# A change to a kernel

A Trainium2 kernel in raw Bass. Each change is traced through the code before it is run; then its result is given, and at the end why.

## The inputs

From the reference program:

~~~python
D_MODEL = 2048
BATCH = 1
SEQ = 256
DEPTH = 1
HEAD_DIM = 128
D_MIX = D_MODEL
POOL_WIDTH = D_MIX // 4
N_POOL_GROUPS = 4
POOL_GROUP_DIM = POOL_WIDTH // N_POOL_GROUPS
POOL_WINDOWS = (2, 4, 8, 16)
ATTN_WIDTH = D_MIX // 2
N_ATTN_HEADS = ATTN_WIDTH // HEAD_DIM
LRU_WIDTH = D_MIX - POOL_WIDTH - ATTN_WIDTH
N_LRU_BLOCKS = 4
LRU_BLOCK_DIM = LRU_WIDTH // N_LRU_BLOCKS
LRU_CONV_WIDTH = 4
LRU_C = 8.0
D_FF = ((8 * D_MODEL // 3 + 255) // 256) * 256
FFN_CONV_WIDTH = 3
Q_BLOCK = 128
N_IN = POOL_WIDTH + 3 * ATTN_WIDTH + N_ATTN_HEADS + 2 * LRU_WIDTH
EPS = 1e-6
DEPTH_2 = 2
CHUNK = 64
N_MEM = 256
N_BRANCH = 4
BRANCH_WIDTH = D_MODEL // 4
N_HEADS = BRANCH_WIDTH // HEAD_DIM
IDX_HEADS = 8
IDX_DIM = 64
TOPK_MAX = 256
ROPE_BASE = 10000.0
W = BRANCH_WIDTH
SPLIT_SIZES = (W, W, W, W, IDX_HEADS * IDX_DIM, IDX_DIM, IDX_HEADS,
               W, W, W, W,
               W, W, W, W,
               W, W,
               N_BRANCH * D_MODEL)
def setup_inputs(seed=0):
    out = dict(first_inputs(seed))
    for name, value in second_inputs(seed + 1).items():
        if name != "x":
            out[name + "_2"] = value
    return out
def setup_inputs(seed=0):
    import zlib
    import numpy as np
    out = dict(_drawn_inputs(seed))
    spreads = {}
    factors = {'lru_conv_b': 4.928,
     'lru_ba': 23.192,
     'lru_bi': 8.0,
     'ffn_conv_b': 7.256,
     'qk_norm_g_2': 8.0,
     'ret_norm_g_2': 5.935,
     'hgrn_norm_g_2': 5.833}
    for name, (base, spread) in spreads.items():
        noise = np.random.default_rng([zlib.crc32(name.encode()), seed]).standard_normal(out[name].shape)
        drawn = base * np.exp(spread * noise) if base else spread * noise
        out[name] = jnp.asarray(drawn.astype(out[name].dtype))
    for name, factor in factors.items():
        out[name] = (out[name] * factor).astype(out[name].dtype)
    return out
~~~

## The kernel

This version passes the check below. Parts that the changes do not touch are left out, as marked.

~~~python
import itertools
from contextlib import ExitStack
import numpy as np
import concourse.bass as bass
from concourse import mybir
F32 = mybir.dt.float32
F32R = mybir.dt.float32r
ALU = mybir.AluOpType
ACT = mybir.ActivationFunctionType
AX = mybir.AxisListType
P = 128
S = 256
# ... lines 13 to 15 left out
NW = 512
# ... lines 17 to 151 left out
class Steps:
    def __init__(self, eng, sem):
        self.eng, self.sem, self.base, self.count, self.outer = eng, sem, 0, 0, []
    def __call__(self, ins):
        ins.then_inc(self.sem, 1)
        self.count += 1
    def settle(self):
        self.eng.wait_ge(self.sem, self.base + self.count)
# ... lines 160 to 167 left out
def build(nc, t):
    with ExitStack() as ctx:
        def sb(name, shape, dt=F32):
            return ctx.enter_context(nc.sbuf_tensor(name, shape, dt))
        def sem(name):
# ... lines 173 to 177 left out
        w_hi = sb("w_hi", [P, RING, KC, NW], F32R)
# ... lines 179 to 195 left out
        pm_all = ctx.enter_context(nc.psum_tensor("pm", [P, 4, NW], F32))
        pm = [pm_all[:, b, :] for b in range(4)]
# ... lines 198 to 274 left out
        Zv = [slot(11, TB, NW), slot(5, TB, NW)]
        S1 = [slot(9, NH, TB, S), slot(6, NH, TB, S)]
        PT1 = [slot((0, 2)[h // 2], 2, TB, S)[:, h % 2, :, :] for h in range(NH)]
        o1 = slot(10, TB, NW)
        y_pool, y_b0, y_lru = slot(8, 4, S), slot(11, 4, S), slot(3, 4, S)
        gate_1 = slot(1, D)
        o_tmp = slot(10, TB, NW)
        mem_f1 = slot(4, KD, S)
        xn_2 = slot(8, TB, D)
        hf_2 = slot(4, KD, S)
        sq_2 = [slot(0, TB, NW), slot(3, TB, NW)]
        con1 = con[:, 2 * P:2 * P + NCON1]
        causal = con1[:, 0:TB * S].rearrange("p (a s) -> p a s", a=TB)
        pool_w = mv[:, 1, 0, :].rearrange("p (g d) -> p g d", g=4)
        F_row = mv[:, 1, 1, 0:S]
        F_parts = mv_r[:, 1, 1, S:2 * S]
        c_parts = [w[0:1, 2:4, :, :].rearrange("p r c n -> p (r c n)") for w in (w_hi, w_lo)]
        c_ones = mv_r[0:1, 1, 1, 0:P]
        F_pick = small_r[:, 0:NH * 2]
        gate_rows = [mv[0:KD, 1, 0, 0:P], con[0:KD, 2 * P:3 * P]]
        gates = [nc.dram_tensor(f"gate_rows{h}", (1, D), F32, kind="Internal").ap() for h in range(2)]
        zf, logf = view(24, S)[0:8, :], view(25, S)[0:8, :]
        wf_hi, wf_lo = view_r(8, KD, 8), view_r(8.5, KD, 8)
        F_t = sc[:, 240:256].rearrange("p (a h) -> p a h", a=TB)
        b_f = sc[0:8, 288:289]
        w_f = small_w[:, 0:KD * 8].rearrange("p (k n) -> p k n", n=8)
        lru_w = small_w[:, KD * 8:KD * 8 + 2 * 4 * P].rearrange("p (g b n) -> p g b n", g=2, b=4)
        gate_b = view(0, D)
        F_acc = view(8, NB, TB, NW)
        fg_rows = view(24, D)
        sw_hi = view_r(52, KD, SMALL)
        sw_lo = view_r(57, KD, SMALL)
        smallT = view(62, S)
        g_tok = view(24, TB, NW)
        u_tok = view(28, TB, NW)
        g_cv = view(32, 4, S)
        a_f = view(36, 4, S)
        aT_hi = view_r(40, 4, S)
        aT_lo = view_r(44, 4, S)
        aT2_hi = view_r(48, 4, S)
        aT2_lo = view_r(52, 4, S)
        junk = view(36, TB, D)
        U = view(0, 5, TB, NW)
        QK2 = view(20, 2, NH, S)
        PT2 = view(20, NH, TB, S)
        qiT = view(20, 4, S)
        kiT = view(24, S)
        score = view(28, TB, S)
        ki2 = view(30, TB, P)
        small_u = view(31, TB, SMALL)
        br_f = view(32, 4, S)
        m_tmp = view(32, TB, NW)
        rel = view(36, IDX_HEADS, TB, S)
        sg = view(36, NB, TB, NW)
        merged = view(52, TB, D)
        yT_hi = view_r(68, 4, S)
        yT_lo = view_r(72, 4, S)
        mT_hi = view_r(0, KD, S)
        mT_lo = view_r(16, KD, S)
        rows_b = view(28, 2, TB, NW)
        rope_t = view(16, TB, NW)
        PT_b = view(28, NH, TB, S)
        T = [view(0, NH, S), view(16, NH, S), view(20, NH, S), view(24, NH, S)]
        spans = (view(10, NH * S // 4), view(8, NH * S // 2))
        A_c = view(28, NH, TB, S)
        sq_c = view(0, NH * S)
        PT_m = view(24, NH, TB, S)
        def sections_as_scores(kb):
            return view(kb, NH, TB, S)
        vec_in, con_in, late_in, cons1_in, mem1_in, band_in, fw_in, lw_in = map(
            sem, ("vec_in", "con_in", "late_in", "cons1_in", "mem1_in", "band_in", "fw_in", "lw_in"))
        x_in = [sem(f"x_in{tb}") for tb in range(TB)]
        mem_in = [sem(f"mem_in{i}") for i in range(4)]
        ada_in = {i: sem(f"ada_in{i}") for i in sorted({load[0] for n in range(len(BLOCKS)) for load in ada_loads(n)})}
        raw_in = [sem(f"raw_in{i}") for i in range(RING)]
        ffn_ada_in = {i: sem(f"ffn_ada_in{i}") for i in range(14, 19)}
        front_in = [sem(f"front_in{i}") for i in range(RAW_DEEP)]
        out_stored, out_half, last_ready = map(sem, ("out_stored", "out_half", "last_ready"))
        hi_done, lo_done, tile_used = map(sem, ("hi_done", "lo_done", "tile_used"))
        evac_act, evac_dve = map(sem, ("evac_act", "evac_dve"))
# ... lines 355 to 361 stand in the diff
        ssq_done, var_done, std_done = map(sem, ("ssq_done", "var_done", "std_done"))
        rows_ready, rowsT_ps, hf_done, hT_ready = map(sem, ("rows_ready", "rowsT_ps", "hf_done", "hT_ready"))
        hss_done, hstd_done, hn_ready, mem_ss, spl_done = map(
            sem, ("hss_done", "hstd_done", "hn_ready", "mem_ss", "spl_done"))
        T_ps, T_sb = map(sem, ("T_ps", "T_sb"))
        logit_ps, max_done, exp_done, P_T_ps, P_T_sb, o_ps = map(
            sem, ("logit_ps", "max_done", "exp_done", "P_T_ps", "P_T_sb", "o_ps"))
        silu_done, y_ready, y_T_ps, y_T_sb, y_split = map(
            sem, ("silu_done", "y_ready", "y_T_ps", "y_T_sb", "y_split"))
        gate_sb, gate_out, gate_in, F_split = map(sem, ("gate_sb", "gate_out", "gate_in", "F_split"))
        lam_in, lam_out = map(sem, ("lam_in", "lam_out"))
        zf_ps, zf_in, zf_out, F_ready, F_ps, F_sb, wf_hi_done, wf_ready = map(
            sem, ("zf_ps", "zf_in", "zf_out", "F_ready", "F_ps", "F_sb", "wf_hi_done", "wf_ready"))
        pool_ps, pool_sb = map(sem, ("pool_ps", "pool_sb"))
        lru_ps, lru_act, lru_dve = map(sem, ("lru_ps", "lru_act", "lru_dve"))
        ff_ps, ff_tap, ff_conv, ff_silu, aT_ready = map(
            sem, ("ff_ps", "ff_tap", "ff_conv", "ff_silu", "aT_ready"))
        small_ps, small_sb, idx_ps, idx_sb, rel_ps, rel_sb, rel_used = map(
            sem, ("small_ps", "small_sb", "idx_ps", "idx_sb", "rel_ps", "rel_sb", "rel_used"))
        rope_done, ret_ps, ret_sb = map(sem, ("rope_done", "ret_ps", "ret_sb"))
        K_ready, A_ps, A_sb = map(sem, ("K_ready", "A_ps", "A_sb"))
        merged_ready, mT_ps, mT_hi_done, mT_ready = map(
            sem, ("merged_ready", "mT_ps", "mT_hi_done", "mT_ready"))
        xb_ready, xT_ps, xT_hi_done, hk_ready, rs_ready, fg_in, x_normed = map(
            sem, ("xb_ready", "xT_ps", "xT_hi_done", "hk_ready", "rs_ready", "fg_in", "x_normed"))
        sw_hi_done, sw_ready, smallT_sb = map(sem, ("sw_hi_done", "sw_ready", "smallT_sb"))
        block = ctx.enter_context(nc.Block())
        END_A, END_B, END_C, END_M = range(1, 5)
        PER_END = 4
        A_FF, A_L, A_PER = 13, 13 + 2 * NFF, IN2 + 16
        V_OUT, V_FF, V_L, V_PER = 2, 2 + NB, 2 + NB + NB * NFF, 16 + NB
        HN0, HN = 2, 4
        P_MEM0, P_MIX, P_Y, P_MEM1, P_FF = 0, 4, 12, 20, 28
        FRONT_SSQ = TB + TB * NB
        LATE = ((52, 3, 5), (57, 5, 8), (65, 7, 9), (74, 3, 11), (85, 17, 28), (113, 1, 1), (117, 2, 3), (120, 4, 9), (134, 6, 12))
        WEIGH_FEEDS = [8, 8, 11, 11, 11, 13, 15, 17, 20, 20, 22, 23, 26, 26, 27, 30, 31, 32, 33, 35, 37, 37, 38, 40,
                       42, 42, 43, 45, 46, 47, 48, 50]
        assert len(WEIGH_FEEDS) == EARLY
        WEIGH_FEEDS += [at + span * i // count for at, count, span in LATE for i in range(count)]
        assert len(WEIGH_FEEDS) == M_GATE2
        SCALED = 6
        def turn_after(feed):
            return next((g for g in range(FT) if RAW_BEFORE[g] is not None and RAW_BEFORE[g] >= feed), None)
        TURN_OF = {0: 7, 1: 9, 2: 9, 3: 13, 5: 15, 6: 16, 7: 15, 8: 20, 9: 20, 14: 29, 15: 30}
        CHUNK_TURNS = {}
        BY_SP = 0
        for _n in range(len(BLOCKS)):
            if _n in TURN_OF:
                _turn = TURN_OF[_n]
            else:
                _last = ada_before(_n)
                _turn = turn_after(WEIGH_FEEDS[_last]) if _last < M_GATE2 else None
                if _turn is not None and 18 in ada_slots(_n):
                    _turn = max(_turn, turn_after(RAW_DEEP_TO - 1))
            if _turn is None:
                break
            CHUNK_TURNS.setdefault(_turn, []).append(_n)
            BY_SP = _n + 1
        X_TURN = turn_after(WEIGH_FEEDS[X_LEFT - 1])
        def front_bank(u, tb=slice(None)):
            b = BANK[FRONT[u]]
            return pg[b][:, tb, :] if b < 2 else pm_all[:, (2, 0)[b - 2]:(4, 2)[b - 2], :][:, tb, :]
        AT0, AT = 2, 2
        @block.sync
        def _(sp):
            def tile(g):
                sp.dma_start(raw_at(g), t["w"][g]).then_inc(front_in[RAW_PLACE[g]], 16)
            def memory(p):
                sp.dma_start(mem_f[:, 4 * p:4 * p + 4, :], t["mem_T"][:, 4 * p:4 * p + 4, :]).then_inc(mem_in[p], 16)
            def rows(tb):
                sp.dma_start(x[:, tb, :], t["x"][:, tb, :]).then_inc(x_in[tb], 16)
            for g in range(FT):
                if RAW_BEFORE[g] is not None:
                    sp.wait_ge(lo_done, RAW_BEFORE[g] + 1)
                if g == 0:
                    memory(0)
                tile(g)
                if g in (1, 3, 5):
                    memory((g + 1) // 2)
                for n in CHUNK_TURNS.get(g, ()):
# ... lines 442 to 509 left out
        def _(act):
# ... lines 511 to 584 left out
            def upto(t):
                nonlocal fed
                while fed < t:
                    g = fed
                    act.wait_ge(front_in[RAW_PLACE[g]] if g < FT else raw_in[g % RING], 16 * (RAW_TURN[g] if g < FT else 1))
                    if g >= RING:
                        act.wait_ge(tile_used, g - RING + 1)
                    act.activation(w_hi[:, g % RING, :, :].rearrange("p c n -> p (c n)"), raw_at(g),
                                   ACT.Copy).then_inc(hi_done, 1)
                    u = front_takes.get(g)
                    if u is not None:
                        act.wait_ge(tile_used, F_END[u])
                        name = FRONT[u]
                        if name == "x":
                            for b in range(4):
                                i = act.activation(X_[:, b, :], front_bank(u)[:, b // 2, b % 2 * S:(b % 2 + 1) * S],
                                                   ACT.Identity, bias=V("conv_b")[:, b:b + 1],
                                                   scale=V("conv_w")[:, 4 * b + 3:4 * b + 4])
                            i.then_inc(evac_act, 1)
                        else:
                            act.activation(flat(front_dest[name]), flat(front_bank(u)), ACT.Copy,
                                           scale=SCALE if name in ("q0", "q1") else 1.0).then_inc(evac_act, 1)
                    for l in range(LAYERS):
                        tb = g - F_END[FRONT.index(f"mk{l}")] - RING
                        if 0 <= tb < TB:
                            mem_head_squares(l, tb)
                    refill_at(g)
                    fed += 1
            def modulated(p, rows, first):
                n = first + 4 * p
                for c in range(2):
                    k = 2 * p + c
                    act.activation(hT_hi[:, k, :], rows[:, k, :], ACT.Identity, bias=mod[:, n + 2 + c:n + 3 + c],
                                   scale=mod[:, n + c:n + c + 1])
                for c in range(2):
                    k = 2 * p + c
                    i = act.activation(rows[:, k, :], rows[:, k, :], ACT.Identity, bias=mod[:, n + 2 + c:n + 3 + c],
                                       scale=mod[:, n + c:n + c + 1])
                i.then_inc(hT_hi_done, 1)
            def rows_T(occ, q, banks, dest, first=None):
                act.wait_ge(rowsT_ps, occ * GT + q + 1)
                for c in range(KC):
                    k = q * KC + c
                    src = pm[q % banks][:, c * S:(c + 1) * S]
                    if first is None:
                        i = act.activation(dest[:, k, :], src, ACT.Copy)
                    else:
                        n = first + 4 * q + c
                        i = act.activation(dest[:, k, :], src, ACT.Identity, bias=mod[:, n + 2:n + 3],
                                           scale=mod[:, n:n + 1])
                i.then_inc(hf_done, 1)
            def attn_at(t, occ, S_, PT):
                def exp(h):
                    act.wait_ge(max_done, occ * NH + h + 1)
                    for tb in range(TB):
                        i = act.activation(S_[:, h, tb, :], S_[:, h, tb, :], ACT.Exp,
                                           bias=nmax[:, 2 * h + tb:2 * h + tb + 1],
                                           accum_out=psum_of[:, 2 * h + tb:2 * h + tb + 1])
                    i.then_inc(exp_done, 1)
                def probs(h):
                    act.wait_ge(P_T_ps, occ * NH + h + 1)
                    act.activation(flat(PT[h]), pm[h][:, :], ACT.Copy).then_inc(P_T_sb, 1)
                upto(t)
                exp(0)
                upto(t + 1)
                exp(1)
                upto(t + 2)
                exp(2)
                upto(t + 3)
                exp(3)
                probs(0)
                upto(t + 4)
                probs(1)
                upto(t + 5)
                probs(2)
                upto(t + 6)
                probs(3)
            def gate_row(h):
                act.wait_ge(gate_T, h + 1)
                act.activation(gate_rows[h], pm[0][0:KD, 0:P], ACT.Copy).then_inc(gate_sb, 1)
            def memory_high(p):
                act.wait_ge(mem_in[p], 16)
                act.activation(flat(hT_hi[:, 4 * p:4 * p + 4, :]), flat(mem_f[:, 4 * p:4 * p + 4, :]), ACT.Copy
                               ).then_inc(hT_hi_done, 1)
            def c_silu():
                for n in range(NB):
                    act.wait_ge(c_ps, n + 1)
                    i = act.activation(flat(c_rows)[:, n * NW:(n + 1) * NW], pm[n][:, :], ACT.Silu)
                i.then_inc(c_ready, 1)
            def refill_mixed(s):
                act.wait_ge(tile_used, 2 * GT + s + 1)
                act.wait_ge(mod_taken, s + 1)
                modulated(s, hf_1, 0)
            act.dma_start(flat(c_rows)[0:1, :], t["c"].partition_broadcast(1)).then_inc(c_in, 16)
            act.dma_start(con[:, 0:2 * P], t["con"][:, 0:2 * P]).then_inc(con_in, 16)
            act.dma_start(vec[:, :], t["vec"]).then_inc(vec_in, 16)
            act.wait_ge(c_in, 16)
            act.activation(c_parts[0], flat(c_rows)[0:1, :], ACT.Copy).then_inc(c_hi_done, 1)
# ... lines 683 to 690 stand in the diff
            upto(5)
            act.wait_ge(x_in[1], 16)
            squares(1, x, sq_1)
            row_std(0)
            upto(6)
            memory_high(3)
            rows_T(0, 0, 3, hf_1)
            upto(10)
            rows_T(0, 1, 3, hf_1)
            upto(12)
            rows_T(0, 2, 3, hf_1)
            upto(15)
            head_std(0, 8)
            rows_T(0, 3, 3, hf_1)
            upto(20)
            rows_T(0, 4, 3, hf_1)
            upto(21)
            rows_T(0, 5, 3, hf_1)
            upto(23)
            refill_mixed(0)
            head_std(1, 8)
            upto(24)
            refill_mixed(1)
            upto(25)
            rows_T(0, 6, 3, hf_1)
            upto(27)
            rows_T(0, 7, 3, hf_1)
            heads_T(0, (2, 3), mk_T[:, 0, :, :], scale=V("mk_g")[:, 0:1])
            heads_T(2, (0, 1), mk_T[:, 1, :, :], scale=V("mk_g")[:, 1:2])
            upto(31)
            refill_mixed(2)
            upto(34)
            refill_mixed(3)
            upto(40)
            refill_mixed(4)
            upto(44)
            refill_mixed(5)
            upto(48)
            refill_mixed(6)
            upto(50)
            act.wait_ge(fw_in, 32)
            act.activation(flat(wf_hi), flat(w_f), ACT.Copy).then_inc(wf_hi_done, 1)
            upto(53)
            refill_mixed(7)
            upto(61)
            act.wait_ge(lam_in, 1)
            act.activation(t8[:, 4:12], t8[:, 4:12], ACT.Exp).then_inc(lam_out, 1)
            act.activation(spl[:, 0:4], spl[:, 4:8], ACT.Exp).then_inc(lam_out, 1)
            act.wait_ge(lam_out, 2)
            act.activation(spl[:, 0:4], spl[:, 0:4], ACT.Ln, bias=1.0).then_inc(lam_out, 1)
            upto(62)
            act.wait_ge(zf_in, 1)
            act.activation(logf, logf, ACT.Exp).then_inc(zf_out, 1)
            act.wait_ge(zf_out, 1)
            act.activation(logf, logf, ACT.Ln, bias=1.0).then_inc(zf_out, 1)
            upto(64)
            for q in range(2):
                act.wait_ge(pool_ps, q + 1)
                act.activation(flat(pool_d[:, 2 * q:2 * q + 2, :]), pm[2 + q][:, :],
                               ACT.Copy).then_inc(pool_sb, 1)
            def gate(n, dst, bias):
                act.wait_ge(lru_ps, n + 1)
                for b in range(4):
                    i = act.activation(dst[:, b, :], pm[b // 2][:, (b % 2) * S:(b % 2 + 1) * S],
                                       ACT.Sigmoid, bias=V(bias)[:, b:b + 1])
                i.then_inc(lru_act, 1)
            upto(66)
            gate(0, GR, "ba")
            upto(68)
            for q in range(2):
                act.wait_ge(pool_ps, q + 3)
                for c in range(2):
                    g = 2 * q + c
                    i = act.activation(y_pool[:, g, :], pm[2 + q][:, c * S:(c + 1) * S], ACT.Copy,
                                       scale=V("pool_scale")[:, g:g + 1])
                i.then_inc(pool_sb, 1)
            upto(70)
            gate(1, GI, "bi")
            act.wait_ge(lru_act, 1)
            act.wait_ge(F_ready, 1)
# ... lines 771 to 901 left out
                def upto(t):
                    nonlocal fed
                    while fed < t:
                        if l < LAYERS - 1 or fed < LTILES:
                            split((tile0 + fed) // GT, (fed % GT,))
                        use = TAKES.get(fed)
                        fed += 1
                        if use is not None:
                            take_use(use)
# ... lines 911 to 1041 left out
        def _(pe):
# ... lines 1043 to 1090 left out
                for tb in range(TB):
                    for h in range(NH):
                        blocks = range(tb + 1) if causal_ else range(TB)
                        for sb_ in blocks:
                            i = pe.matmul(pm[tb][:, h * P:(h + 1) * P], PT[h][:, sb_, tb * P:(tb + 1) * P],
                                          v[:, sb_, h * P:(h + 1) * P], start=(sb_ == 0),
                                          stop=(sb_ == blocks[-1]))
                    i.then_inc(o_ps, 1)
            def heads_of(v):
                return [v[:, h, :, :] for h in range(NH)]
            def y_T(occ, rows):
                pe.wait_ge(y_ready, occ + 1)
                transposes(rows, (2, 3), y_T_ps)
            def gate_row(h):
                first = (M_GATE1, M_GATE2)[h]
                pe.wait_ge(ada_used, first + KD)
                pe.transpose(pm[0][0:KD, 0:P], mod[:, first:first + KD], ident).then_inc(gate_T, 1)
            done = 0
            def column_passes(out, k, slot, c, b):
                hi, lo = (w[:, slot, c, b * P:(b + 1) * P] for w in (w_hi, w_lo))
                pe.matmul(out, hi, hT_hi[:, k, :], start=k == 0 and b % 2 == 0, stop=False)
                pe.matmul(out, hi, hT_lo[:, k, :], start=False, stop=False)
                return pe.matmul(out, lo, hT_hi[:, k, :], start=False, stop=k == KD - 1 and b % 2 == 1)
            def upto(t):
                nonlocal done
                while done < t:
                    u, j = F_TILES[done]
                    before = BEFORE[u]
                    if j == 0 and before is not None:
                        if FRONT[before].startswith("o"):
                            pe.wait_ge(evac_dve, V_OUT + before - F_OUT + 1)
                        else:
                            pe.wait_ge(evac_act, F_ACTS[before])
                        if FRONT[before] == "x":
                            pe.wait_ge(lru_dve, 1)
                    if j == 0 and FRONT[u] == "p":
                        pe.wait_ge(T_sb, 2)
                    if j == 0 and FRONT[u] == "q0":
                        pe.wait_ge(T_sb, 4)
                    if j == 0 and FRONT[u] == "o3":
                        pe.wait_ge(y_ready, 2)
                    if FRONT[u] == "mk0" and j % 2 == 0:
                        pe.wait_ge(hT_ready, P_MEM0 + j // 2 + 1)
                    if FRONT[u] in ("y", "o0", "mv1", "g0"):
                        pe.wait_ge(hT_ready, {"y": P_MIX, "o0": P_Y, "mv1": P_MEM1, "g0": P_FF}[FRONT[u]] + j + 1)
                    pe.wait_ge(lo_done, done + 1)
                    for c in range(KC):
                        k = j * KC + c
                        if FRONT[u] in COLUMNS:
                            for b in range(4):
                                i = column_passes(front_bank(u)[:, b // 2, b % 2 * S:(b % 2 + 1) * S], k, done % RING, c, b)
                        else:
                            for tb in range(TB):
                                i = passes(front_bank(u, tb), hT, k, tb, done % RING, c, k == 0, k == KD - 1)
                    i.then_inc(tile_used, 1)
                    done += 1
            def attn_at(t, occ, v, keys, forget):
                upto(t)
                pe.wait_ge(evac_act, F_ACTS[FRONT.index(keys)])
                for h in range(NH):
                    for tb in range(TB):
                        out = pm[h][:, tb * S:(tb + 1) * S]
                        pe.matmul(out, Q1[occ][:, h, tb * P:(tb + 1) * P], K1[occ][:, h, :], start=True, stop=False)
                        i = pe.matmul(out, F_pick[:, forget + h:forget + h + 1].to_broadcast([P, P]), F_parts,
                                      start=False, stop=True)
                    i.then_inc(logit_ps, 1)
                for h in range(NH):
                    upto(t + 4 + h)
                    pe.wait_ge(exp_done, occ * NH + h + 1)
                    for sb_ in range(TB):
                        for tb in range(TB):
                            i = pe.transpose(pm[h][:, sb_ * S + tb * P:sb_ * S + (tb + 1) * P],
                                             S1[occ][:, h, tb, sb_ * P:(sb_ + 1) * P], ident)
                    i.then_inc(P_T_ps, 1)
                upto(t + 10)
                pe.wait_ge(P_T_sb, (occ + 1) * NH)
                outs(PT1, v)
            def busy(count):
                for _ in range(count):
                    pe.matmul(pg[0][:, 0, :], hT_hi[:, 0, 0:P], flat(hT_hi[:, 0:2, :]), start=True, stop=True)
# ... lines 1171 to 1177 stand in the diff
            pe.wait_ge(c_lo_done, 1)
            for n in range(NB):
                pe.matmul(pm[n][:, :], c_ones, c_parts[1][:, n * NW:(n + 1) * NW], start=False, stop=True
                          ).then_inc(c_ps, 1)
            upto(4)
            busy(8)
            upto(5)
            pe.wait_ge(rows_ready, 1)
            pe.wait_ge(c_ready, 1)
            rows_T_normed(0)
            upto(6)
            rows_T_normed(1)
            upto(8)
            rows_T_normed(2)
            upto(10)
            pe.wait_ge(hf_done, 1)
            rows_T_normed(3)
            upto(14)
            pe.wait_ge(hf_done, 2)
            rows_T_normed(4)
            upto(18)
            pe.wait_ge(hf_done, 3)
            rows_T_normed(5)
            upto(22)
            pe.wait_ge(hf_done, 4)
            rows_T_normed(6)
            upto(25)
            pe.wait_ge(hf_done, 5)
            rows_T_normed(7)
            pe.wait_ge(hf_done, GT - 2)
            pe.wait_ge(hn_ready, 1)
            transposes(mk_tok[0], (2, 3), T_ps)
            pe.wait_ge(hf_done, GT)
            pe.wait_ge(hn_ready, 2)
            transposes(mk_tok[1], (0, 1), T_ps)
            upto(56)
            pe.wait_ge(evac_act, F_ACTS[FRONT.index("p")])
            pe.wait_ge(fw_in, 32)
            pe.wait_ge(hT_ready, P_MIX + GT)
            pe.wait_ge(wf_ready, 1)
            for k in range(KD):
                out = pm[2][0:8, 0:S]
                pe.matmul(out, wf_hi[:, k, :], hT_hi[:, k, :], start=(k == 0), stop=False)
                pe.matmul(out, wf_lo[:, k, :], hT_hi[:, k, :], start=False, stop=False)
                i = pe.matmul(out, wf_hi[:, k, :], hT_lo[:, k, :], start=False, stop=(k == KD - 1))
            i.then_inc(zf_ps, 1)
            upto(60)
            pe.wait_ge(zf_in, 1)
            pe.wait_ge(band_in, 16)
            for q in range(2):
                for c in range(2):
                    g = 2 * q + c
                    for sb_ in range(TB):
                        i = pe.matmul(pm[2 + q][:, c * S:(c + 1) * S], Zp[:, sb_, g * P:(g + 1) * P],
                                      band[:, sb_, g, :], start=(sb_ == 0), stop=(sb_ == 1))
                i.then_inc(pool_ps, 1)
            def gate(n):
                for b in range(4):
                    i = pe.matmul(pm[b // 2][:, (b % 2) * S:(b % 2 + 1) * S], lru_w[:, n, b, :],
                                  X_[:, b, :], start=True, stop=True)
                i.then_inc(lru_ps, 1)
            upto(62)
            pe.wait_ge(evac_act, F_ACTS[FRONT.index("q0")])
            pe.wait_ge(lru_dve, 1)
            gate(0)
            upto(64)
            pe.wait_ge(pool_sb, 2)
            pe.wait_ge(cons1_in, 16 * 2)
            for q in range(2):
                for c in range(2):
                    g = 2 * q + c
                    i = pe.matmul(pm[2 + q][:, c * S:(c + 1) * S], pool_w[:, g, :], pool_d[:, g, :],
                                  start=True, stop=True)
                i.then_inc(pool_ps, 1)
            upto(66)
            pe.wait_ge(lru_act, 1)
            gate(1)
            upto(68)
            pe.wait_ge(pool_sb, 4)
            pe.wait_ge(F_ready, 1)
# ... lines 1258 to 1344 left out
                def upto(t):
                    nonlocal done
                    while done < t:
                        u = USE_AT[done]
                        use = USES[u]
                        j = done - use.first
                        b = (l * len(USES) + u) % 2
                        if j == 0:
                            if u < 2:
                                pe.wait_ge(evac_dve, v0 - 1 + u)
                            elif USES[u - 2].kind in ("col", "gate"):
                                pe.wait_ge(evac_act, evac0 + USES[u - 2].acts)
                            else:
                                pe.wait_ge(evac_dve, v0 + USES[u - 2].dves)
                        if use.kind == "branch":
                            lhs = (yT_hi, yT_lo)
                            if j == 0 and use.n == 0:
                                pe.wait_ge(section, end + END_A + use.branch)
                        elif use.kind == "out":
                            lhs = (mT_hi, mT_lo)
                            if use.n == 0 and j % 2 == 0:
                                pe.wait_ge(mT_ready, l * NB + j // 2 + 1)
                        else:
                            lhs = hT
                            if u == 0 and j % 2 == 0:
                                pe.wait_ge(hk_ready, l * NB + j // 2 + 1)
                        pe.wait_ge(lo_done, tile0 + done + 1)
                        if l == LAYERS - 1 and done == LTILES - 1:
                            for tb in range(TB):
                                for c in range(KC):
                                    k = j * KC + c
                                    i = passes(pg[b][:, tb, :], lhs, k, tb, done % RING, c, False, c == KC - 1)
                                i.then_inc(last_ready, 1)
                            return
                        for c in range(KC):
                            k = j * KC + c
                            for tb in range(TB):
                                i = passes(pg[b][:, tb, :], lhs, k, tb, done % RING, c, k == 0,
                                           k == use.tiles * KC - 1)
                        i.then_inc(tile_used, 1)
                        done += 1
# ... lines 1386 to 1524 left out
        def _(dve):
# ... lines 1526 to 1620 left out
            def upto(t):
                nonlocal fed
                while fed < t:
                    g = fed
                    dve.wait_ge(hi_done, g + 1)
                    tt(flat(w_lo[:, g % RING, :, :]), raw_at(g),
                       flat(w_hi[:, g % RING, :, :]).bitcast(F32), ALU.subtract).then_inc(lo_done, 1)
                    if g in outs_at:
                        residual(outs_at[g])
                    for i in weighs.get(g, ()):
                        if i == 0:
                            dve.wait_ge(c_ready, 1)
                        weigh(i)
                    refill_at(g)
                    fed += 1
# ... lines 1636 to 1692 left out
            dve.memset(c_ones.bitcast(F32), 1.0).then_inc(ones_in, 1)
            dve.wait_ge(c_in, 16)
            dve.wait_ge(c_hi_done, 1)
            tt(c_parts[1], flat(c_rows)[0:1, :], c_parts[0].bitcast(F32), ALU.subtract).then_inc(c_lo_done, 1)
# ... lines 1697 to 2012 left out
                def upto(t):
                    nonlocal fed
                    while fed < t:
                        if l < LAYERS - 1 or fed < LTILES:
                            split((tile0 + fed) // GT, (fed % GT,))
                        use = ENDS.get(fed - RING)
                        fed += 1
                        if use is not None and use.kind == "branch":
                            merge(use)
                        elif use is not None and use.kind == "out":
                            add_out(use)
# ... lines 2024 to 2374 left out
~~~

## The check

Each version is built for the chip and then run in the instruction-level simulator with its race detector on. The run must end, and the outputs must be finite and agree with the reference within bounds. A version can fail by a data race, a semaphore race, a deadlock, NaN or inf, wrong values, a read of memory that it has not written, or a refusal by the build. The simulator fills memory that was never written with NaN and refuses most reads of bytes that still belong to an earlier tile. The race detector takes semaphore waits and drains, with what follows from them, as order. Queue order serves between TensorE's matmuls and transposes, except in the row-tile case below; on another engine it does not order a compute instruction's write after an earlier compute instruction's read, whatever the distance. It also counts as data races, when nothing orders them, two engines on one PSUM bank and 32-partition quadrant, reads included; two matmuls from different row tiles of one tiling mode into one bank and quadrant; and two Pool instructions in which different Q7 cores both read or both write the same 16 partitions, the cores being counted from each operand's start partition. A wait on an engine's compute instruction covers its earlier compute instructions. Most reads of SBUF or PSUM bytes last written under another tensor's name are refused, padding included.

## Change 1, to the kernel above

~~~diff
--- before.py
+++ after.py
@@ -355,7 +355,7 @@
         dve_step, act_step = map(sem, ("dve_step", "act_step"))
         section = sem("section")
         waited = sem("waited")
-        c_hi_done, c_lo_done, ones_in = map(sem, ("c_hi_done", "c_lo_done", "ones_in"))
+        c_hi_done, c_lo_done, c_hi_used, ones_in = map(sem, ("c_hi_done", "c_lo_done", "c_hi_used", "ones_in"))
         c_in, c_ps, c_ready, ada_used, gate_T, mod_taken, mod2_ready = map(
             sem, ("c_in", "c_ps", "c_ready", "ada_used", "gate_T", "mod_taken", "mod2_ready"))
         hT_hi_done, hm_ready, xr_ready = map(sem, ("hT_hi_done", "hm_ready", "xr_ready"))
@@ -683,8 +683,9 @@
             memory_high(0)
             upto(2)
             memory_high(1)
+            act.wait_ge(c_hi_used, 1)
+            upto(4)
             c_silu()
-            upto(4)
             memory_high(2)
             act.wait_ge(x_in[0], 16)
             squares(0, x, sq_1)
@@ -1171,7 +1172,8 @@
             pe.wait_ge(ones_in, 1)
             pe.wait_ge(c_hi_done, 1)
             for n in range(NB):
-                pe.matmul(pm[n][:, :], c_ones, c_parts[0][:, n * NW:(n + 1) * NW], start=True, stop=False)
+                i = pe.matmul(pm[n][:, :], c_ones, c_parts[0][:, n * NW:(n + 1) * NW], start=True, stop=False)
+            i.then_inc(c_hi_used, 1)
             pe.wait_ge(hT_hi_done, 1)
             busy(7)
             upto(1)
~~~

### Trace

1. Hunks, in order.
   - Semaphores: `c_hi_used` is added beside `c_hi_done, c_lo_done, ones_in`.
   - ACT: before, `c_silu()` then `upto(4)`. Now `act.wait_ge(c_hi_used, 1)`, `upto(4)`, `c_silu()`. This touches `w_hi` slots 2 and 3, `hi_done`, `c_rows`, and `pm[0..3]`.
   - PE: the last of the NB matmuls on `c_parts[0]` now carries `c_hi_used` +1.

2. Where the c parts live. `c_parts = [w[0:1, 2:4, :, :]... for w in (w_hi, w_lo)]`. So `c_parts[0]` is partition 0 of `w_hi` slots 2 and 3, and `c_parts[1]` is partition 0 of `w_lo` slots 2 and 3. Tile g writes `w_hi[:, g % RING, :, :]` on ACT and `w_lo[:, g % RING, :, :]` on DVE, over all 128 partitions. Slots 2 and 3 exist, so RING is at least 4. Tiles 0 and 1 miss the c parts, while tiles 2 and 3 cover them.

3. The new semaphore. `c_hi_used` gets one increment, from the n = 3 matmul (pm has four banks). It rests on a matmul, not on a nop. The Trainium skill's PSUM page says matmuls start and complete in program order, so value 1 covers all four reads of `c_parts[0]` by PE. One incrementer and one wait leave no ambiguity.

4. Can the new wait hang? PE reaches those matmuls after `ones_in` (DVE memset) and `c_hi_done` (the ACT copy before `memory_high(0)`). Neither needs ACT past the new wait. `upto(4)` asks for `front_in` of tiles 2 and 3; `if g >= RING` is false for both. Then `c_silu` waits for `c_ps` up to 4, which PE gives after `upto(1)` and `c_lo_done`. PE's `upto(1)` needs `lo_done` 1, from tile 0. No cycle shows.

5. PSUM in `c_silu`. It still waits `c_ps` n+1 before reading `pm[n]`, and PE's later use of pm in `rows_T_normed(0)` still follows `c_ready`. PE's tiles before that go to front banks, and tile order on PE is unchanged. This closes on `act.wait_ge(c_ps, n + 1)` and `pe.wait_ge(c_ready, 1)`.

6. Who else reads `c_parts[0]`? DVE does: `tt(c_parts[1], flat(c_rows)[0:1, :], c_parts[0].bitcast(F32), ALU.subtract).then_inc(c_lo_done, 1)`. It waits for `c_in` and `c_hi_done`. Is ACT's write of tile 2 ordered after this read?
   - Before the change: ACT's `c_silu` waited `c_ps`, PE's second matmuls waited `c_lo_done`, and that comes from this tt. The chain held.
   - Now: ACT waits `c_hi_used`. PE's four matmuls waited only `ones_in` and `c_hi_done`. `ones_in` comes from the DVE memset, which is earlier than the tt and so does not cover it. `c_hi_done` comes from ACT itself.
   - ACT's other printed waits up to tile 3: `mem_in[0]`, `mem_in[1]`, `front_in` for tiles 0 to 3. SP would wait `lo_done` only where `RAW_BEFORE[g]` is not None; those values and ACT's `refill_at` are in left-out lines. The first chunk turn in `TURN_OF` is 7, and a turn is by construction a g with a wait.
   Thus in the printed lines nothing orders ACT's tile-2 write of partition 0 of `w_hi` slot 2 after the DVE read.

7. The other half: who writes `c_parts[1]`? DVE's tile 2 writes `w_lo` slot 2 after `hi_done` 3. PE reads the same bytes in `c_parts[1][:, n * NW:(n + 1) * NW]`, after `busy(7)`, `upto(1)` and `c_lo_done`.
   - Before: `hi_done` 3 came after `c_silu`, so after `c_ps` 4 and all four reads.
   - Now: ACT signals `hi_done` 3 and 4 with only `c_hi_used` behind it, which is before PE's low matmuls.
   DVE's `upto` for g = 2 waits `hi_done` alone, and `weigh` with `c_ready` first appears at feed 8. DVE lines between the tt and its first tiles are left out. On the printed lines, `w_lo` slot 2 may be overwritten while PE is still reading the c low part; tile 3 does the same for slot 3.

8. `c_rows`: read by ACT's first copy, by the DVE tt, and written by `c_silu`. `c_silu` still follows `c_ps`, which follows `c_lo_done`, so that write stays ordered.

9. Weighing. The new semaphore guards one of three readers of slots 2 and 3. The removed ordering leaves two unordered pairs: DVE read of `w_hi` against ACT's tile 2, and PE read of `w_lo` against DVE's tile 2. The detector judges by semaphore order, so the first pair would be reported even if DVE finishes early in time. Wrong values could follow, but the race should be met first. The forecast is a data race on SBUF in the weight ring.

Verdict before the run: it fails with a data race (chance of passing: 5 in 100).

### Result

The version failed with a data race.

~~~text
RaceCondition: Single-core race (core 0)
WRITE(w_hi) without proper synchronization with prior op READ(w_hi) which is DVE instruction #2, but this WRITE is only synchronized with DVE instructions through #1.
Prior Instruction I-17329 : DVE TensorTensor wait:S[c_hi_done]>=1 out=[dt.float32r@w_lo_set+2048:[[4096, 1], [1, 2048]]] in=[dt.float32@R_set+12288:[[19456, 1], [1, 2048]], dt.float32@w_hi_set+2048:[[4096, 1], [1, 2048]]] op=AluOpType.subtract  update:S[c_lo_done]++1
Current Instruction I-698 : ACT Activation wait:S[front_in2]>=16 out=[dt.float32r@w_hi_set+2048:[[4096, 128], [1, 1024]]] in=[dt.float32@w_raw_set+2048:[[4096, 128], [1, 1024]], 0, 1, 0] func=ActivationFunctionType.Copy  update:S[hi_done]++1
~~~

## Trying a fix

Step 6 found this pair: I-17329, DVE instruction #2, reads `w_hi_set+2048`; ACT's I-698 overwrites it, synchronized only through DVE #1. Step 7's `w_lo` pair needs mending too. ACT needs `c_lo_done` before tile 2; DVE needs all four low matmuls counted in `c_ps`.

~~~diff
--- before.py
+++ after.py
@@ -685,4 +685,5 @@
             memory_high(1)
             act.wait_ge(c_hi_used, 1)
+            act.wait_ge(c_lo_done, 1)
             upto(4)
             c_silu()
@@ -1625,4 +1626,6 @@
                 while fed < t:
                     g = fed
+                    if g == 2:
+                        dve.wait_ge(c_ps, NB)
                     dve.wait_ge(hi_done, g + 1)
                     tt(flat(w_lo[:, g % RING, :, :]), raw_at(g),
~~~

ACT's tiles 2 and 3 now follow both readers of the high part, and DVE's follow PE's low reads. `c_ps` can reach `NB` without DVE tile 2, since PE needs only tile 0 and `c_lo_done`, so no cycle is printed. ACT still splits both tiles before `c_silu`. The remaining risk is a left-out reader or refill that relied on the old place of `c_silu`; it looks small. Chance of passing: 88 in 100.

The patched version passed the check.

The run confirms that both waits together close the reported race without a deadlock; the version was not run on a chip. The `c_lo_done` wait cures the fault and gives up the overlap of ACT's tile 2 with the subtract.

The `c_ps` wait guessed at left-out DVE lines and was not tested alone. "Step 7's `w_lo` pair needs mending too" is unproved: the message reports the `w_hi` pair alone, and the printed lines do not show whether left-out code orders the other.

"PE needs only tile 0 and `c_lo_done`" is false: it also waits for `ones_in`, `c_hi_done` and `hT_hi_done`.

## Why change 1 failed

The rule comes from the message and the check: a write needs an order made by waits or drains after every earlier read of the same bytes on another engine. In the kernel before the change, `c_silu()` stood first and supplied it, as the `c_ps` increments it waits for follow `pe.wait_ge(c_lo_done, 1)`. Change 1 put ACT's tile 2 ahead of those waits and behind `c_hi_used`, whose matmuls wait for nothing that covers the DVE subtract.

The Trainium skill's architecture page says engines run in parallel and that unsynchronised access to the same memory is a real hazard, so the missing order is real on a chip.

The trace in hindsight. The forecast was right. Step 6 decided it.

Step 9, "leaves two unordered pairs", says more than is shown: the message bears out one. Step 7 limited the `w_lo` pair to the printed lines.

Step 6, "a turn is by construction a g with a wait", does not hold by construction for 7: `TURN_OF` is a literal table, and of the two only `turn_after` tests `RAW_BEFORE`. Its list of ACT's printed waits also omits `act.wait_ge(c_in, 16)`; that wait follows ACT's own DMA, so it adds no order after the subtract.

Step 5 rested on left-out `BANK`: `front_bank` can return `pm_all`. The patched version's run settles that doubt and step 4's hang for the repaired order.

To carry over. When a buffer's reuse is moved ahead of a consumer that waited at the end of a chain, list every engine that reads the buffer and check that the new wait reaches each one, since a matmul's semaphore covers another engine only up to what the matmul's own engine had waited for by then.
